# A change to a kernel

A Trainium2 kernel in raw Bass. Each change is traced through the code before it is run; then its result is given, and at the end why.

## The inputs

From the reference program:

~~~python
D_MODEL = 1024
BATCH = 1
SEQ = 512
DEPTH = 2
N_MIXERS = 2
MIX_WIDTH = D_MODEL
X_WIDTH = D_MODEL // 4
N_X_HEADS = 4
X_HEAD_DIM = X_WIDTH // N_X_HEADS
SEQ_MIX_WIDTH = MIX_WIDTH - X_WIDTH
LIN_HEAD_DIM = 128
N_LIN_HEADS = SEQ_MIX_WIDTH // LIN_HEAD_DIM
CONV_WIDTH = 4
CHUNK = 64
SB_HEAD_DIM = 64
N_SB_HEADS = SEQ_MIX_WIDTH // SB_HEAD_DIM
SB_BLOCK = 128
N_MEM = 256
D_FF = 4 * D_MODEL
EPS = 1e-6
N_A_LAYERS = (DEPTH + 1) // 2
N_B_LAYERS = DEPTH // 2
IN_A = 4 * SEQ_MIX_WIDTH + 2 * N_LIN_HEADS + X_WIDTH
IN_B = 3 * SEQ_MIX_WIDTH + X_WIDTH
DEPTH_2 = 1
HG_HEADS = 8
HG_DK = 128
HG_DV = D_MODEL // HG_HEADS
HG_KW = HG_HEADS * HG_DK
HG_VW = HG_HEADS * HG_DV
HG_CHUNK = 32
CONV_WIDTH_2 = D_MODEL
CONV_K = 31
IN_SIZES = (HG_KW, HG_KW, HG_VW, HG_VW, CONV_WIDTH_2, CONV_WIDTH_2, D_MODEL, D_MODEL)
IN_SPLITS = tuple(int(s) for s in np.cumsum(IN_SIZES)[:-1])
N_IN = sum(IN_SIZES)
PEER_HEADS = 8
PEER_NKEYS = 128
PEER_EXPERTS = PEER_NKEYS * PEER_NKEYS
def setup_inputs(seed=0):
    out = dict(first_inputs(seed))
    for name, value in second_inputs(seed + 1).items():
        if name != "x":
            out[name + "_2"] = value
    return out
def setup_inputs(seed=0):
    import zlib
    import numpy as np
    out = dict(_drawn_inputs(seed))
    spreads = {}
    factors = {'mem_norm': 3.521,
     'dt_bias_a': 8.0,
     'ada_b_2': 7.698,
     'norm1_g_2': 8.0,
     'lb_logits_2': 3.765,
     'hg_norm_g_2': 8.0,
     'conv_b_2': 64.0,
     'conv_ln_g_2': 64.0,
     'conv_ln_b_2': 64.0,
     'norm2_g_2': 40.023,
     'final_g_2': 7.812}
    for name, (base, spread) in spreads.items():
        noise = np.random.default_rng([zlib.crc32(name.encode()), seed]).standard_normal(out[name].shape)
        drawn = base * np.exp(spread * noise) if base else spread * noise
        out[name] = jnp.asarray(drawn.astype(out[name].dtype))
    for name, factor in factors.items():
        out[name] = (out[name] * factor).astype(out[name].dtype)
    return out
~~~

## The kernel

This version passes the check below. Parts that the changes do not touch are left out, as marked.

~~~python
from contextlib import ExitStack
import concourse.bass as bass
from concourse import mybir
F32 = mybir.dt.float32
F32R = mybir.dt.float32r
U32 = mybir.dt.uint32
ALU = mybir.AluOpType
ACT = mybir.ActivationFunctionType
AX_X = mybir.AxisListType.X
P = 128
SEQ = 512
D = 1024
DT = D // P
TT = SEQ // P
DEPTH = 2
XW = D // 4
# ... lines 17 to 29 left out
LEVELS = 7
HH = 8
CONV_B = 31
PH = 8
NKEY = 128
TOPK = 16
HP = 2 * PH
RING = 4
UNIT_K = 8
UNIT_N = 256
# ... lines 40 to 46 stand in the diff
class Unit:
    def __init__(self, u, src, cols, slot, load, before):
        self.u, self.src, self.cols = u, src, cols
        self.slot, self.load, self.before = slot, load, before
        self.then = None
def build(nc, a, out):
    ctx = ExitStack()
    with ctx:
        def sb(name, shape, dt=F32):
            return ctx.enter_context(nc.sbuf_tensor(name, shape, dt))
        def sem(name):
            return ctx.enter_context(nc.semaphore(name))
        ring = sb("weight_ring", [P, RING, UNIT_K * UNIT_N])
        X = sb("residual", [P, DT, SEQ])
        with nc.sbuf_tensor("split_normed", [P, DT, SEQ], F32R) as split_H:
            pass
        H = sb("normed", [P, DT, SEQ])
# ... lines 64 to 66 left out
        ARENA = 24960
        with nc.sbuf_tensor("split_arena", [P, ARENA], F32R) as split_arena:
            pass
        arena = sb("arena", [P, ARENA])
        ident = sb("ident", [P, P])
# ... lines 72 to 77 left out
        zeros = sb("zeros", [P, P])
        level_mask = sb("level_mask", [P, LEVELS, P])
# ... lines 80 to 92 left out
        memv = sb("mem_values", [P, DEPTH, 2, XW])
# ... lines 94 to 96 left out
        psum = [ctx.enter_context(nc.psum_tensor(f"bank{i}", [P, 512], F32)) for i in range(8)]
        voff = {}
        at = 0
        for name, n in VROWS:
            voff[name] = at
            at += n
        VN = at
        def vcol(name, i):
            return vec[:, voff[name] + i:voff[name] + i + 1]
        def region(off, tiles, width=SEQ):
# ... lines 107 to 112 stand in the diff
        s_mem = sem("mem_landed")
        s_vec = sem("vectors_landed")
# ... lines 115 to 118 left out
        count = {"aux": 0, "unit": 0}
        uses = [0] * 8
        units = []
        def aux(bank):
            count["aux"] += 1
            uses[bank] += 1
            return Tile(psum_full, count["aux"], bank, uses[bank])
        slot_units = [[] for _ in range(RING)]
        def unit(src, cols=UNIT_N, slots=RING):
            held = slot_units[len(units) % slots]
            u = Unit(len(units), src, cols, len(units) % slots, len(held) + 1, held[-1] if held else None)
            held.append(u)
            units.append(u)
            return u
# ... lines 133 to 138 stand in the diff
        ada_units, ada_tiles = [], []
        def follow(u):
# ... lines 141 to 146 left out
        def close_ada():
            first = ada_tiles[-1].end if ada_tiles else 0
# ... lines 149 to 151 left out
        def column_units(w, first, n, ada=False):
# ... lines 153 to 209 left out
        GH = 3
# ... lines 211 to 304 left out
        zga_units, zga_tiles = column_units(w2, Z_GA, D // UNIT_N)
        hg_sums = [aux(4 + h % 4) for h in range(HH)]
        ya_units, ya_tiles = column_units(a["w_a_2"][0], 0, D // UNIT_N)
        wo_units, wo_tiles = column_units(a["w_out_2"][0], 0, D // UNIT_N)
        split_units(ya_units + wo_units)
        norms.append(aux(4))
        key_turn = [aux(4 + i) for i in range(HP // 4)]
        SG = 2
        pq_units, pq_tiles, tok_turns, peer_scores = [], [], [], [[]]
        wq = k_major(a["peer_wq_2"][0])
# ... lines 315 to 321 stand in the diff
        peer_scores.append([aux(4 + i) for i in range(HP // 4)])
# ... lines 323 to 330 stand in the diff
        out_turn = [[aux(2 * (n % 2) + i) for i in range(2)] for n in range(TT)]
        q_f = region(0, LH)
        k_f = region(LH * SEQ, LH)
        v_f = region(2 * LH * SEQ, LH)
# ... lines 335 to 339 left out
        beta6 = arena[0:LH, A_SMALL:A_SMALL + SEQ]
        gc6 = arena[0:LH, A_SMALL + SEQ:A_SMALL + 2 * SEQ]
# ... lines 342 to 393 left out
        wide_lo = split_region(A2 + DT * SEQ, DT)
        wide_w = [split_arena[:, F2 + i * 2048:F2 + (i + 1) * 2048].rearrange("p (s n) -> p s n", n=1024) for i in range(2)]
# ... lines 396 to 411 stand in the diff
        part_u, part_f = rs[:, 0:NE].bitcast(U32), rs[:, NE:2 * NE]
# ... lines 413 to 427 stand in the diff
        rstd_ready = sem("rstd_ready")
        norm_out = sem("normed_ready")
# ... lines 430 to 479 left out
        gate2_ready = sem("output_gate_ready")
        s_keys = sem("keys_landed")
# ... lines 482 to 499 stand in the diff
            eng.wait_ge(t.sem, t.n)
        def have(eng, t):
            eng.wait_ge(bank_out[t.bank], t.use)
        def free(pe, t):
            if t.use > 1:
                pe.wait_ge(bank_out[t.bank], t.use - 1)
# ... lines 506 to 513 left out
            def link(self, ins):
                self.eng.wait_ge(self.s, self.mark(ins))
            def wait(self, n):
                self.eng.wait_ge(self.s, n)
        def bc_mid(ap, n):
            return ap.unsqueeze(1).to_broadcast([ap.shape[0], n, ap.shape[1]])
        def bc_last(ap, n):
            return ap.unsqueeze(2).to_broadcast([ap.shape[0], ap.shape[1], n])
# ... lines 522 to 536 left out
        for name, _ in VROWS:
# ... lines 538 to 540 left out
        for name, n in VROWS:
            r = 0
            while r < n:
                j, p0 = divmod(voff[name] + r, P)
# ... lines 545 to 550 stand in the diff
            sp.dma_start(x_rows, a["x"].rearrange("o (t p) d -> p (o t) d", p=P)).then_inc(s_x, 16)
            sp.dma_start(mem_rows, a["mem"].rearrange("o (t p) d -> p (o t) d", p=P)).then_inc(s_mem, 16)
            def load(u):
                if u.before:
                    sp.wait_ge(half_done, 2 * (u.before.u + 1))
                sp.dma_start(ring[:, u.slot, 0:u.src.shape[1] * u.cols].rearrange("p (k n) -> p k n", n=u.cols),
                             u.src).then_inc(landed[u.slot], 16)
            def load_mlp(l):
                up, down = k_major(a["w_up"][l]), k_major(a["w_down"][l])
                with sp.Fori(0, QUARTERS) as i:
                    for j, u in enumerate(mlps[l]["units"]):
                        src = (up[:, :, bass.ds(i * (4 * UNIT_N) + j * UNIT_N, UNIT_N)] if j < 4 else
                               down[:, bass.ds(i * QT, QT), (j - 4) * UNIT_N:(j - 3) * UNIT_N])
                        sp.wait_ge(half_done, i * 16 + 2 * (u.before.u + 1))
                        sp.dma_start(ring[:, u.slot, :].rearrange("p (k n) -> p k n", n=UNIT_N),
                                     src).then_inc(landed[u.slot], 16)
# ... lines 567 to 579 left out
            for n in range(TT):
                have(sp, out_turn[n][0])
                have(sp, out_turn[n][1])
                sp.dma_start(out[0, n * P:(n + 1) * P, :], h_tok[:, n, :]).then_inc(stored, 16)
            sp.wait_ge(stored, 16 * TT)
        @block.gpsimd
        def _(pool):
# ... lines 587 to 608 left out
            for u in ada_units:
                if u.layer == 0:
                    pool.wait_ge(landed[u.slot], 16 * u.load)
                    pool.tensor_tensor(raw(u), raw(u), bc_last(c_col[:], UNIT_N), ALU.mult).then_inc(mod_scaled, 1)
# ... lines 613 to 623 left out
            def split_half(u, h, w, waits, at):
                part = raw(u)[:, :, h * P:(h + 1) * P]
                hi, lo = [x[:, (u.split + h) % w[0].shape[1], :].rearrange("p (k n) -> p k n", n=P) for x in w]
                for s_, v in waits:
                    pool.wait_ge(s_, v)
                pool.tensor_tensor(hi, part, bc_mid(ones[:], DT), ALU.mult).then_inc(split_hi, 1)
                pool.wait_ge(split_hi, at)
                pool.tensor_tensor(lo, part, f32(hi), ALU.subtract).then_inc(split_ready, 1)
# ... lines 632 to 647 left out
            for h in range(HH):
                for lv in range(LEVELS):
                    half = 1 << lv
# ... lines 651 to 655 left out
                    mid = b[:, :, half - 1:half].to_broadcast([P, SEQ // (2 * half), half])
                    pool.tensor_tensor(dif[:, :, 0:half], mid, b[:, :, 0:half], ALU.subtract)
                    pool.tensor_tensor(dif[:, :, half:], b[:, :, half:], mid, ALU.subtract).then_inc(h_sub, 1)
# ... lines 659 to 662 left out
            for i, u in enumerate(ya_units + wo_units):
                for h in range(2):
                    t = hg[HH - 1]["o"]
# ... lines 666 to 699 stand in the diff
            def norm_sum(t, width=SEQ, sq=None):
                i = nrm[0]
                nrm[0] += 1
                free(pe, t)
                for k in range(DT):
                    pe.wait_ge(sq_ready, DT * i + k + 1)
                    m = pe.matmul(psum[t.bank][:, 0:width], ones[:], sq[:, k, :] if sq is not None else
# ... lines 707 to 709 left out
                    else:
                        m.then_inc(psum_full, 1)
            def block_of(u, k, c, n=P):
                return ring[:, u.slot, k * u.cols + c:k * u.cols + c + n]
            def project(us, tiles, rhs, width=SEQ, ready=None):
                for j, u in enumerate(us):
                    pe.wait_ge(landed[u.slot], 16 * u.load)
                    for h in range(2):
# ... lines 718 to 724 left out
                        m.then_inc(half_done, 1)
                    modulation(u.then)
            def modulation(u):
# ... lines 728 to 734 left out
                for h in range(2):
                    pe.matmul(psum[t.bank][:, c + h:c + h + 1], mod_part[u.layer][:, u.ada % 2, h * P:(h + 1) * P], ones[:, 0:1],
                              start=True, stop=True).then_inc(half_done, 1)
# ... lines 738 to 740 left out
            def turn(t, parts):
                free(pe, t)
                at = 0
# ... lines 744 to 747 left out
                m.then_inc(psum_full, 1)
            def cross_attention(l):
                c = cross[l]
                q, kk, vv = memq_of[l], memk[:, l], memv[:, l]
                def scores(x):
                    r = slice((x % 2) * XD, (x % 2) * XD + XD)
                    for b in range(2):
# ... lines 755 to 760 left out
                        m.then_inc(psum_full, 1)
# ... lines 762 to 764 left out
                for x in range(XH):
# ... lines 766 to 777 left out
                    m.then_inc(psum_full, 1)
# ... lines 779 to 783 left out
            def split_product(u, h, w, t, a_hi, a_lo, ready):
                hi, lo = [x[:, (u.split + h) % w[0].shape[1], :].rearrange("p (k n) -> p k n", n=P) for x in w]
# ... lines 786 to 850 left out
            for g, d in enumerate(delta):
                heads = range(g * GH, (g + 1) * GH)
# ... lines 853 to 1031 left out
            def hgrn_kv(h):
# ... lines 1033 to 1038 left out
                m.then_inc(psum_full, 1)
            def hgrn_out(h):
# ... lines 1041 to 1050 left out
                m.then_inc(psum_full, 1)
# ... lines 1052 to 1055 left out
            for h in range(HH):
                def gate(k):
                    u, t = zg_units[h // 2], zg_tiles[h]
                    if k == 0:
                        pe.wait_ge(landed[u.slot], 16 * u.load)
                        free(pe, t)
                    m = pe.matmul(psum[t.bank][:], block_of(u, k, (h % 2) * P), H[:, k, :], start=k == 0, stop=k == DT - 1)
                    if k == DT - 1:
                        m.then_inc(half_done, 1)
# ... lines 1065 to 1068 left out
                m.then_inc(psum_full, 1)
                if h:
                    hgrn_kv(h - 1)
                for lv in range(LEVELS):
# ... lines 1073 to 1079 left out
                    m.then_inc(psum_full, 1)
# ... lines 1081 to 1091 left out
            for us, tiles, hi, lo, base in ((ya_units, ya_tiles, split_H, mixed_lo, IN_MIXED),
                                            (wo_units, wo_tiles, merged_hi, merged_lo, IN_MERGED)):
                for j, t in enumerate(tiles):
# ... lines 1095 to 1097 left out
                    split_product(u, h, wide_w, t, hi, lo, lambda k: pe.wait_ge(in_split, base + k + 1) if j == 0 else None)
# ... lines 1099 to 1102 left out
            def key_scores(n, i):
                t = peer_scores[n][i]
                free(pe, t)
                for x in pq_tiles[4 * i:4 * i + 4]:
                    have(pe, x)
                for j in range(4):
                    m = pe.matmul(blk(psum[t.bank], j), blk(pq_f[:, 4 * i + j, :], n), blk(keys_t, 4 * i + j), start=True,
                                  stop=True)
# ... lines 1111 to 1117 stand in the diff
                        for i in range(2):
# ... lines 1119 to 1143 stand in the diff
                if n + 2 < TT:
                    for i in range(HP // 4):
                        key_scores(n + 2, i)
            norm_sum(norms[5])
            for n in range(TT):
                for i in range(2):
                    for j in range(4):
                        if n == 0:
                            normed(4 * i + j)
                    turn(out_turn[n][i], [blk(H[:, 4 * i + j, :], n) for j in range(4)])
        @block.scalar
        def _(act):
# ... lines 1156 to 1163 left out
            def norm_scale(t, src, ready, width=SEQ, scale=1.0 / D, sq=None):
# ... lines 1165 to 1176 left out
                act.activation(rstd[:, 0, 0:width], rstd[:, 0, 0:width], ACT.Exp, scale=-0.5).then_inc(rstd_ready, 1)
            def head_scale(tiles, base, src, scale, ready=None, tail=None):
                def finish(i):
# ... lines 1180 to 1186 left out
                    act.activation(rstd[:, i % 2, :], rstd[:, i % 2, :], ACT.Exp, scale=-0.5).then_inc(hr_ready, 1)
# ... lines 1188 to 1194 left out
            def take(t, dst, func=ACT.Copy, width=SEQ, rows=slice(0, P)):
                full(act, t)
                act.activation(dst, psum[t.bank][rows, 0:width], func).then_inc(bank_out[t.bank], 1)
# ... lines 1198 to 1215 left out
            def mlp(l):
                m = mlps[l]
                for k in range(DT):
                    act.wait_ge(norm_out, DT * pre_mlp[l] + k + 1)
                    act.activation(in_hi[:, k, :], H[:, k, :], ACT.Copy).then_inc(in_high, 1)
# ... lines 1221 to 1338 left out
            for h in range(SH):
                if h + 1 < SH:
                    logs(h + 1)
                for j, t in enumerate(stick[h]["sum"]):
# ... lines 1343 to 1345 left out
                    act.activation(attn_f[:, TT * (h % 2) + j, j * P:], psum[t.bank][:, j * P:],
                                   ACT.Exp).then_inc(bank_out[t.bank], 1)
# ... lines 1348 to 1354 left out
            act.activation(lb[:], lb[:], ACT.Exp).then_inc(lb_exp, 1)
# ... lines 1356 to 1376 left out
            act.activation(rstd[:, 1, :], psum[ln_mean.bank][:], ACT.Copy, scale=1.0 / D).then_inc(bank_out[ln_mean.bank], 1)
# ... lines 1378 to 1389 left out
            for h in range(HH):
                e = hg[h]
                for lv in range(LEVELS):
                    act.wait_ge(h_sub, h * (LEVELS + 1) + lv + 1)
                    act.activation(h_dif[:, lv % 2, :], h_dif[:, lv % 2, :], ACT.Exp).then_inc(h_exp, 1)
# ... lines 1395 to 1400 left out
                act.activation(h_eb, hb_f[:, h, :], ACT.Exp).then_inc(h_tail, 1)
# ... lines 1402 to 1410 left out
            for k, t in enumerate(zga_tiles):
                take(t, zga_f[:, k, :], ACT.Sigmoid)
# ... lines 1413 to 1418 left out
                act.wait_ge(merged, k + 1)
                act.activation(merged_hi[:, k, :], sqb[:, k % 2, :], ACT.Copy).then_inc(in_high, 1)
# ... lines 1421 to 1427 stand in the diff
                    for n in range(TT):
# ... lines 1429 to 1447 stand in the diff
                take(out_turn[n][0], h_tok[:, n, 0:512])
        @block.vector
        def _(dve):
# ... lines 1451 to 1453 left out
            def take(t, dst, width=SEQ, rows=slice(0, P)):
                full(dve, t)
                dve.tensor_copy(dst, psum[t.bank][rows, 0:width]).then_inc(bank_out[t.bank], 1)
# ... lines 1457 to 1462 left out
            def normalize_split(gain, hi, lo, base):
                nrm[0] += 1
                dve.wait_ge(rstd_ready, nrm[0])
                for k in range(DT + 1):
# ... lines 1467 to 1469 left out
                    if k:
                        dve.wait_ge(in_high, base + k)
                        dve.tensor_tensor(lo[:, k - 1, :], H[:, k - 1, :], f32(hi[:, k - 1, :]), ALU.subtract).then_inc(
                            in_split, 1)
            def add_branch(gain):
# ... lines 1475 to 1477 left out
                for k in range(DT + 1):
# ... lines 1479 to 1481 left out
                    if k:
                        ch.wait(marks[k - 1])
                        dve.tensor_tensor(X[:, k - 1, :], X[:, k - 1, :], Y[:, k - 1, :], ALU.add).then_inc(x_ready, 1)
            def sum_modulation(u):
                if u.layer:
                    dve.wait_ge(landed[u.slot], 16 * u.load)
                    dve.tensor_tensor(raw(u), raw(u), bc_last(c_col[:], UNIT_N), ALU.mult).then_inc(mod_scaled, 1)
                dve.wait_ge(mod_scaled, u.ada + 1)
                if u.ada >= 2:
                    dve.wait_ge(half_done, 2 * (ada_units[u.ada - 2].u + 1))
                dve.tensor_reduce(mod_part[u.layer][:, u.ada % 2, :], raw(u).rearrange("p k n -> p n k"), AX_X,
                                  ALU.add).then_inc(mod_sum, 1)
            def keep_modulation(layer):
                t = ada_tiles[layer]
                full(dve, t)
                dve.tensor_tensor(ada[:].rearrange("p a k -> p (a k)")[:, t.first:t.end], psum[t.bank][:, 0:t.end - t.first],
                                  vec[:, voff["ada_b_2"] + t.first:voff["ada_b_2"] + t.end], ALU.add).then_inc(
                    bank_out[t.bank], 1)
            def mlp(l):
                m = mlps[l]
                ch.link(dve.memset(Y[:, :, :], 0.0))
                if l == 0:
                    dve.sem_inc(up_ready, 2)
                with dve.Fori(0, QUARTERS) as i:
# ... lines 1506 to 1511 left out
                    for k, t in enumerate(m["down_tiles"]):
                        dve.wait_ge(t.sem, i * 16 + t.n)
                        dve.tensor_tensor(Y[:, k, :], Y[:, k, :], psum[t.bank][:], ALU.add).then_inc(bank_out[t.bank], 1)
# ... lines 1515 to 1570 left out
            for lv in range(LEVELS):
# ... lines 1572 to 1574 left out
                s3, d3 = chunks(src), chunks(dst)
# ... lines 1576 to 1593 left out
            for g, d in enumerate(delta):
                heads = range(g * GH, (g + 1) * GH)
# ... lines 1596 to 1818 left out
            for h in range(HH):
# ... lines 1820 to 1825 left out
                dve.tensor_tensor(chunks(score), chunks(psum[t.bank]), bc_mid(ident[:], TT), ALU.mult).then_inc(
                    bank_out[t.bank], 1)
                def pairs(lv):
                    half = 1 << lv
# ... lines 1830 to 1838 left out
                    dve.tensor_tensor(v[0][:, :, half:], v[3][:, :, half:], v[1][:, :, half:], ALU.mult).then_inc(h_pairs, 1)
# ... lines 1840 to 1868 left out
            for k, t in enumerate(ya_tiles):
# ... lines 1870 to 1873 left out
                part = sqb[:, k % 2, :]
                dve.tensor_tensor(part, psum[t.bank][:], zga_f[:, k, :], ALU.mult).then_inc(bank_out[t.bank], 1)
                have(dve, t)
                dve.tensor_tensor(part, part, yb_f[:, k, :], ALU.add).then_inc(merged, 1)
# ... lines 1878 to 1880 left out
            for k, t in enumerate(wo_tiles):
                full(dve, t)
                dve.scalar_tensor_tensor(X[:, k, :], psum[t.bank][:], ada[:, 2, k:k + 1], X[:, k, :], ALU.mult,
                                         ALU.add).then_inc(bank_out[t.bank], 1)
            modulate(1)
            s3 = score_s.rearrange("p (i c) -> p i c", c=P)
            left_keys = work_a.rearrange("p (i c) -> p i c", c=P)
            left_sums = work_a.rearrange("p (h c) -> p h c", c=TOPK * TOPK)
            sums = work_b
            def best16(groups, val, idx, src, left):
                for lo in (0, 8):
                    cur = src if lo == 0 else left
# ... lines 1893 to 1917 stand in the diff
                hit4 = sums.rearrange("p (h k x) -> p h k x", k=TOPK, x=TOPK)
                for side, dst in ((0, e_first), (1, e_second)):
                    ch.link(dve.tensor_scalar(part_u[:, es], pos2, 4 if side == 0 else 15, None,
                                              ALU.logical_shift_right if side == 0 else ALU.bitwise_and))
                    ch.link(dve.tensor_copy(part_f[:, es], part_u[:, es]))
# ... lines 1923 to 1999 stand in the diff
                        k = 4 * i + j
# ... lines 2001 to 2006 stand in the diff
            normalize(X, H, lambda k: vcol("final_g_2", k))
            for n in range(TT):
                take(out_turn[n][1], h_tok[:, n, 512:1024])
_INS = ["x", "mem", "mem_norm", "norm_pre_mix", "norm_post_mix", "norm_pre_mlp", "norm_post_mlp", "w_in_a", "conv_w_a",
        "a_log_a", "dt_bias_a", "onorm_a", "w_in_b", "w_mem_kv", "w_out", "w_up", "w_down", "c_2", "ada_w_2", "ada_b_2",
        "norm1_g_2", "w_in_2", "lb_logits_2", "hg_norm_g_2", "w_a_2", "conv_w_2", "conv_b_2", "conv_ln_g_2",
        "conv_ln_b_2", "w_b_2", "w_out_2", "norm2_g_2", "peer_wq_2", "peer_keys_2", "peer_u_2", "peer_v_2", "final_g_2"]
def kernel(**inputs):
    import numpy as np
    import concourse.bacc as bacc
# ... lines 2017 to 2024 stand in the diff
    build(nc, aps, out)
    return run(nc, [arrays], core_ids=[0]).results[0]["out"]
~~~

## The check

Each version is built for the chip and then run in the instruction-level simulator with its race detector on. The run must end, and the outputs must be finite and agree with the reference within bounds. A version can fail by a data race, a semaphore race, a deadlock, NaN or inf, wrong values, a read of memory that it has not written, or a refusal by the build. The simulator fills memory that was never written with NaN and refuses most reads of bytes that still belong to an earlier tile.

## Change 1, to the kernel above

~~~diff
--- before.py
+++ after.py
@@ -40,7 +40,12 @@
 QUARTERS = 4
 QT = FF // P // QUARTERS
 HALVES = 4
-GATHER = 16
+GROUP = 4
+NE = PH * TOPK
+NROW = TT * NE
+NGRP = NROW // GROUP
+BLK_GRP = NE // GROUP
+EARLY = 64
 class Tile:
     def __init__(self, sem, n, bank, use):
         self.sem, self.n, self.bank, self.use = sem, n, bank, use
@@ -107,6 +112,7 @@
             return arena[:, off:off + tiles * width].rearrange("p (t n) -> p t n", n=width)
         landed = [sem(f"weights_landed{i}") for i in range(RING)]
         half_done = sem("half_unit_done")
+        row_done = sem("row_summed")
         psum_full = sem("psum_full")
         bank_out = [sem(f"bank_read{i}") for i in range(8)]
         s_x = sem("x_landed")
@@ -133,6 +139,9 @@
         def half_tile(u, half, bank):
             uses[bank] += 1
             return Tile(half_done, 2 * u.u + half + 1, bank, uses[bank])
+        def row_tile(n, bank):
+            uses[bank] += 1
+            return Tile(row_done, NE * (n + 1), bank, uses[bank])
         def k_major(w):
             return w.rearrange("(k p) n -> p k n", p=P)
         ADA_N = 6 * D // P
@@ -315,7 +324,7 @@
         for g in range(PH // SG):
             for j in range(SG * g, SG * (g + 1)):
                 pq_units.append(unit(wq[:, :, UNIT_N * j:UNIT_N * (j + 1)], slots=2))
-                pq_tiles += [half_tile(pq_units[-1], h, (2 * j + h) % 4) for h in range(2)]
+                pq_tiles += [half_tile(pq_units[-1], h, (2 * j + h) % 4 if g < 2 else 2 + h) for h in range(2)]
             if g == 0:
                 tok_turns = [[aux(2 * (n % 2) + i) for i in range(2)] for n in range(TT)]
             peer_scores[0].append(aux(4 + g))
@@ -323,8 +332,8 @@
         peer_back = []
         row_sums = []
         for n in range(TT):
-            row_sums.append([aux(i) for i in range(2)])
-            peer_back.append([aux(2 + i) for i in range(2)])
+            row_sums.append([row_tile(n, 2 * (n % 2) + i) for i in range(2)])
+            peer_back.append([aux(2 * (n % 2) + i) for i in range(2)])
             if n + 2 < TT:
                 peer_scores.append([aux(4 + i) for i in range(HP // 4)])
         norms.append(aux(4))
@@ -396,16 +405,16 @@
         mod_gain = sb("modulated_gain", [P, 2, DT])
         pq_f = region(0, HP)
         key_rows = arena[:, F2:F2 + HP * P].rearrange("p (i d) -> p i d", d=P)
-        rows = arena[:, HP * SEQ:HP * SEQ + GATHER * D].rearrange("p (s d) -> p s d", d=D)
+        h_flat = H[:, :, :].rearrange("p a n -> p (a n)")
+        row_slots = [arena[:, HP * SEQ + i * 2 * D:HP * SEQ + (i + 1) * 2 * D] for i in range(8)] + [
+            ring[:, 0, :], ring[:, 1, :], h_flat[:, 0:2 * D], h_flat[:, 2 * D:4 * D]]
         keys_t, score_s = ring[:, 2, :], ring[:, 3, :]
         work_a, work_b = [memk[:, i, :, :].rearrange("p t n -> p (t n)") for i in range(2)]
         h_tok = Y[:, :, :].rearrange("p a n -> p (a n)").rearrange("p (t d) -> p t d", d=D)
-        y_acc = H[:, :, :].rearrange("p a n -> p (a n)").rearrange("p (t d) -> p t d", d=D)
         tk = sqb[:, :, :].rearrange("p a n -> p (a n)")
         top_v = tk[:, 0:HP * TOPK].rearrange("p (i k) -> p i k", k=TOPK)
         top_i = tk[:, HP * TOPK:2 * HP * TOPK].bitcast(U32).rearrange("p (i k) -> p i k", k=TOPK)
         top_f = tk[:, 2 * HP * TOPK:3 * HP * TOPK].rearrange("p (i k) -> p i k", k=TOPK)
-        NE = PH * TOPK
         best = tk[:, 3 * HP * TOPK:3 * HP * TOPK + NE].rearrange("p (h k) -> p h k", k=TOPK)
         pos_u = tk[:, 3 * HP * TOPK + NE:3 * HP * TOPK + 2 * NE].bitcast(U32).rearrange("p (h k) -> p h k", k=TOPK)
         rs = rstd[:, :, :].rearrange("p a n -> p (a n)")
@@ -413,15 +422,12 @@
         e_first, e_second = rs[:, 2 * NE:3 * NE], rs[:, 3 * NE:4 * NE]
         gates = [rs[:, (4 + i) * NE:(5 + i) * NE] for i in range(2)]
         experts = [rs[:, (6 + i) * NE:(7 + i) * NE].bitcast(U32) for i in range(2)]
-        expert_w = sb("expert_weight", [P, NE])
         iota16 = sb("iota16", [P, TOPK])
         iota_i = sb("iota16_int", [P, TOPK], mybir.dt.int32)
-        row_ids = sb("row_ids", [P, 2, TOPK], U32)
-        dots = sb("dots", [P, TOPK])
-        row_w = sb("row_weights", [P, TOPK])
-        y_sum = y_acc[:, 2, :]
-        diag = y_acc[:, 3, :].rearrange("p (k c) -> p k c", c=P)
-        gate_pass = sb("gate_pass", [P, 1])
+        dots = sb("dots", [P, 4, GROUP])
+        row_act = sb("row_gelu", [P, 4, GROUP])
+        y_sum = memv[:, :, :, :].rearrange("p l t w -> p (l t w)")
+        diag = [sb("row_diagonals", [P, GROUP, P]), level_mask[:, 0:GROUP, :]]
         gate_sum = sb("gate_sum", [P, 2, PH])
         sq_ready = sem("square_ready")
         sq_used = sem("square_summed")
@@ -482,18 +488,11 @@
         id_ready = sem("expert_ids_ready")
         soft_in = sem("gate_logits_ready")
         soft_out = sem("gate_exp_ready")
-        row_landed = [sem(f"row_landed{i}") for i in range(GATHER)]
-        ids_copied = sem("row_ids_copied")
-        pass_done = sem("slots_passed")
-        row_free = sem("row_free")
-        odd_free = sem("odd_row_free")
+        row_landed = [sem(f"row_landed{i}") for i in range(len(row_slots))]
         diag_ready = sem("diagonals_ready")
-        dots_taken = sem("dots_kept")
-        w_copied = sem("expert_weights_copied")
-        act_in = sem("expert_dots_ready")
-        act_out = sem("expert_gelu_ready")
-        y_ready = sem("expert_sum_ready")
-        y_taken = sem("expert_sum_taken")
+        dot_ready = sem("row_dot_ready")
+        gelu_ready = sem("row_gelu_ready")
+        gate_norm = sem("gates_normalized")
         gates_act = sem("gate_logs_ready")
         tok_exp = sem("token_decay_ready")
         def full(eng, t):
@@ -545,6 +544,28 @@
                 m = min(n - r, P - p0)
                 row_parts.append((vec_rows[p0:p0 + m, j, :], row_src[name][r:r + m, :]))
                 r += m
+        slot_of, held, fill = [], [], []
+        holder = [None] * len(row_slots)
+        filled = [0] * len(row_slots)
+        for r in range(NROW):
+            s = r % 8 if r < EARLY else (r - EARLY) % len(row_slots)
+            slot_of.append(s)
+            held.append(holder[s])
+            holder[s] = r
+            filled[s] += 1
+            fill.append(filled[s])
+        search_at = {}
+        for g, at in ((1, 0), (2, 5), (3, 9)):
+            search_at[0, g] = (at, 2)
+        for g in range(PH // SG):
+            search_at[1, g] = (14 + 4 * g, 2)
+            for n in range(2, TT):
+                search_at[n, g] = (BLK_GRP * (n - 1) + 8 * g, 1)
+        PIECES = 8
+        search_end = {k: at + PIECES // pace - 1 for k, (at, pace) in search_at.items()}
+        exp_after = {e + 1: k for k, e in search_end.items()}
+        scores_after = {13: 1, **{BLK_GRP * (n - 1): n for n in range(2, TT)}}
+        norm_after = {e + 3: k for k, e in search_end.items()}
         block = ctx.enter_context(nc.Block())
         @block.sync
         def _(sp):
@@ -666,34 +687,17 @@
                     split_half(u, h, wide_w, ((landed[u.slot], 16 * u.load),
                                               (bank_out[t.bank], t.use) if i == 0 else (half_done, 2 * u.u + h - 1)),
                                u.split + h + 1)
-            pool.memset(gate_pass[:], 0.0).then_inc(pass_done, 1)
-            phase = 0
-            for n in range(TT):
-                for table in (a["peer_u_2"][0], a["peer_v_2"][0]):
-                    if phase % 2 == 0 and n:
-                        pool.wait_ge(odd_free, PH + n * NE // 2)
-                    with pool.Fori(0, PH // 2) as i:
-                        pool.wait_ge(pass_done, i * 9 + (phase * 36 + 1))
-                        pool.wait_ge(id_ready, i + (n * (PH // 2) + 1))
-                        pool.tensor_tensor(gate_pass[:], zeros[:, 0:1], zeros[:, 0:1], ALU.add).then_inc(pass_done, 1)
-                        for half in range(2):
-                            ch2 = pool.tensor_copy(row_ids[:, half, :],
-                                                   experts[n % 2][:, bass.ds(i * (2 * TOPK) + half * TOPK, TOPK)])
-                            ch2.then_inc(ids_copied, 1)
-                            for k in range(TOPK):
-                                if k % 4 == 0:
-                                    if k == 0:
-                                        pool.wait_ge(ids_copied, i * 2 + (phase * PH + half + 1))
-                                    pool.wait_ge(row_free, i * (2 * TOPK) + (phase * NE + half * TOPK + k + 4))
-                                    if phase % 2:
-                                        pool.wait_ge(odd_free, i * TOPK + (n * NE // 2 + half * TOPK // 2 + k // 2 + 2))
-                                    pool.wait_ge(pass_done, i * 9 + (phase * 36 + half * 4 + k // 4 + 2))
-                                    pool.tensor_tensor(gate_pass[:], zeros[:, 0:1], zeros[:, 0:1], ALU.add).then_inc(
-                                        pass_done, 1)
-                                pool.indirect_dma_start(rows[:, k, :], None, table,
-                                                        bass.IndirectOffsetOnAxis(ap=row_ids[:, half, k:k + 1], axis=0)
-                                                        ).then_inc(row_landed[k], 16)
-                    phase += 1
+            for r in range(NROW):
+                n, c = divmod(r, NE)
+                if c % (SG * TOPK) == 0:
+                    pool.wait_ge(id_ready, n * (PH // SG) + c // (SG * TOPK) + 1)
+                if held[r] is not None:
+                    pool.wait_ge(row_done, held[r] + 1)
+                elif slot_of[r] >= 8:
+                    pool.wait_ge(half_done, 2 * (pq_units[-1].u + 1))
+                pool.indirect_dma_start(row_slots[slot_of[r]], None, a["peer_uv"],
+                                        bass.IndirectOffsetOnAxis(ap=experts[n % 2][:, c:c + 1], axis=0)
+                                        ).then_inc(row_landed[slot_of[r]], 16)
         @block.tensor
         def _(pe):
             nrm = [0]
@@ -1111,7 +1115,26 @@
                 m.then_inc(psum_full, 1)
             for t in key_turn:
                 have(pe, t)
-            for g in range(PH // SG):
+            def sum_rows(i):
+                n = i // BLK_GRP
+                pe.wait_ge(diag_ready, GROUP * (i + 1))
+                if i % BLK_GRP == 0:
+                    for t in row_sums[n]:
+                        free(pe, t)
+                for j in range(GROUP):
+                    r = GROUP * i + j
+                    for t, c in zip(row_sums[n], (0, 512)):
+                        m = pe.matmul(psum[t.bank][:], diag[i % 2][:, j, :], row_slots[slot_of[r]][:, D + c:D + c + 512],
+                                      start=r % NE == 0, stop=r % NE == NE - 1)
+                    m.then_inc(row_done, 1)
+            def query_tile(x):
+                u, h, t = pq_units[x // 2], x % 2, pq_tiles[x]
+                pe.wait_ge(landed[u.slot], 16 * u.load)
+                free(pe, t)
+                for k in range(DT):
+                    m = pe.matmul(psum[t.bank][:], block_of(u, k, h * P), H[:, k, :], start=k == 0, stop=k == DT - 1)
+                m.then_inc(half_done, 1)
+            for g in range(2):
                 project(pq_units[SG * g:SG * (g + 1)], pq_tiles[2 * SG * g:2 * SG * (g + 1)], H, ready=normed if g == 0 else None)
                 if g == 0:
                     for n in range(TT):
@@ -1119,25 +1142,18 @@
                             turn(tok_turns[n][i], [blk(H[:, 4 * i + j, :], n) for j in range(4)])
                 key_scores(0, g)
             pre[0] += 1
+            for i in range(2 * SG * 2):
+                sum_rows(i)
+                query_tile(2 * SG * 2 + i)
+                if i % (2 * SG) == 2 * SG - 1:
+                    key_scores(0, 2 + i // (2 * SG))
             for i in range(HP // 4):
                 key_scores(1, i)
-            pe.sem_inc(odd_free, PH)
             for n in range(TT):
-                for t in row_sums[n]:
-                    free(pe, t)
-                    pe.matmul(psum[t.bank][:], zeros[:], level_mask[:, 0:TT, :].rearrange("p l c -> p (l c)"), start=True, stop=False)
-                with pe.Fori(0, PH) as i:
-                    for k in range(1, TOPK, 2):
-                        if k == 1:
-                            pe.wait_ge(diag_ready, i + (n * PH + 1))
-                        pe.wait_ge(row_landed[k], i * 16 + 16 * ((2 * n + 1) * PH + 1))
-                        for t, c in zip(row_sums[n], (0, 512)):
-                            m = pe.matmul(psum[t.bank][:], diag[:, k // 2, :], rows[:, k, c:c + 512], start=False, stop=False)
-                        m.then_inc(odd_free, 1)
-                pe.wait_ge(y_ready, n + 1)
-                for t, c in zip(row_sums[n], (0, 512)):
-                    pe.matmul(psum[t.bank][:], ident[:], y_acc[:, 0, c:c + 512], start=False, stop=False)
-                    pe.matmul(psum[t.bank][:], ident[:], y_acc[:, 1, c:c + 512], start=False, stop=True).then_inc(psum_full, 1)
+                for i in range(max(BLK_GRP * n, 2 * SG * 2) + (n > 0), BLK_GRP * (n + 1)):
+                    sum_rows(i)
+                if n + 1 < TT:
+                    sum_rows(BLK_GRP * (n + 1))
                 for i in range(2):
                     have(pe, row_sums[n][i])
                     turn(peer_back[n][i], [y_sum[:, (4 * i + j) * P:(4 * i + j + 1) * P] for j in range(4)])
@@ -1421,7 +1437,11 @@
             norm_scale(norms[4], X, lambda eng, k: have(eng, wo_tiles[k]))
             for i, t in enumerate(key_turn):
                 take(t, keys_t[:, 512 * i:512 * (i + 1)])
-            for g in range(PH // SG):
+            def gate_exp(n, g):
+                es = slice(SG * g * TOPK, SG * (g + 1) * TOPK)
+                act.wait_ge(soft_in, n * (PH // SG) + g + 1)
+                act.activation(gates[n % 2][:, es], gates[n % 2][:, es], ACT.Exp).then_inc(soft_out, 1)
+            for g in range(2):
                 for i in range(2 * SG * g, 2 * SG * (g + 1)):
                     take(pq_tiles[i], pq_f[:, i, :])
                 if g == 0:
@@ -1429,19 +1449,33 @@
                         for i in range(2):
                             take(tok_turns[n][i], h_tok[:, n, 512 * i:512 * (i + 1)])
                 take(peer_scores[0][g], score_s[:, 512 * g:512 * (g + 1)])
-            for n in range(TT + 1):
-                if n:
-                    act.wait_ge(soft_in, 4 * n)
-                    act.activation(gates[(n - 1) % 2], gates[(n - 1) % 2], ACT.Exp).then_inc(soft_out, 1)
-                if 0 < n < TT:
-                    act.wait_ge(id_ready, 4 * n)
-                    for i, t in enumerate(peer_scores[n]):
-                        take(t, score_s[:, 512 * i:512 * (i + 1)])
-                if n:
-                    act.wait_ge(act_in, n)
-                    act.activation(expert_w[:], expert_w[:], ACT.Gelu).then_inc(act_out, 1)
-                    for i, t in enumerate(row_sums[n - 1]):
-                        take(t, y_sum[:, 512 * i:512 * (i + 1)])
+            gate_exp(0, 0)
+            for i in range(NGRP):
+                act.wait_ge(dot_ready, GROUP * (i + 1))
+                act.activation(row_act[:, i % 4, :], dots[:, i % 4, :], ACT.Gelu).then_inc(gelu_ready, 1)
+                if i < 4 * SG:
+                    x = 4 * SG + i
+                    take(pq_tiles[x], pq_f[:, x, :])
+                    if i % (2 * SG) == 2 * SG - 1:
+                        g = 2 + i // (2 * SG)
+                        take(peer_scores[0][g], score_s[:, 512 * g:512 * (g + 1)])
+                if i in exp_after:
+                    gate_exp(*exp_after[i])
+                if i in scores_after:
+                    n = scores_after[i]
+                    act.wait_ge(id_ready, n * (PH // SG))
+                    for x, t in enumerate(peer_scores[n]):
+                        take(t, score_s[:, 512 * x:512 * (x + 1)])
+                if i % BLK_GRP == 0 and i:
+                    for x, t in enumerate(row_sums[i // BLK_GRP - 1]):
+                        if x == 0 and i > BLK_GRP:
+                            for b in peer_back[i // BLK_GRP - 2]:
+                                full(act, b)
+                        take(t, y_sum[:, 512 * x:512 * (x + 1)])
+            for b in peer_back[TT - 2]:
+                full(act, b)
+            for x, t in enumerate(row_sums[TT - 1]):
+                take(t, y_sum[:, 512 * x:512 * (x + 1)])
             log_exp_table()
             norm_scale(norms[5], X, lambda eng, k: eng.wait_ge(x_ready, 4 * DT + 1))
             for n in range(TT):
@@ -1893,25 +1927,33 @@
                     for i in range(groups):
                         ch.mark(dve.max(val[:, i, lo:lo + 8], cur[:, i, :]))
                     m = ch.n
+                    if groups > 2:
+                        yield
                     for i in range(groups):
                         ch.wait(m - groups + 1 + i)
                         ch.mark(dve.max_index(idx[:, i, lo:lo + 8], val[:, i, lo:lo + 8], cur[:, i, :]))
                         if lo == 0:
                             ch.mark(dve.match_replace(left[:, i, :], val[:, i, lo:lo + 8], cur[:, i, :], -3.0e38))
                     ch.wait(ch.n)
+                    if groups > 2 and lo == 0:
+                        yield
             def search(n, g):
                 halves = slice(2 * SG * g, 2 * SG * (g + 1))
                 heads = slice(SG * g, SG * (g + 1))
                 es = slice(SG * g * TOPK, SG * (g + 1) * TOPK)
                 ne = SG * TOPK
-                best16(2 * SG, top_v[:, halves, :], top_i[:, halves, :], s3[:, halves, :], left_keys)
+                have(dve, peer_scores[n][g])
+                yield from best16(2 * SG, top_v[:, halves, :], top_i[:, halves, :], s3[:, halves, :], left_keys)
                 ch.link(dve.tensor_copy(top_f[:, halves, :], top_i[:, halves, :]))
                 pair = top_v[:, halves, :].rearrange("p (h s) k -> p h s k", s=2)
                 grid = [P, SG, TOPK, TOPK]
+                yield
                 ch.link(dve.tensor_tensor(sums.rearrange("p (h x y) -> p h x y", x=TOPK, y=TOPK),
                                           pair[:, :, 0, :].unsqueeze(3).to_broadcast(grid),
                                           pair[:, :, 1, :].unsqueeze(2).to_broadcast(grid), ALU.add))
-                best16(SG, best[:, heads, :], pos_u[:, heads, :], sums.rearrange("p (h c) -> p h c", c=TOPK * TOPK), left_sums)
+                yield from best16(SG, best[:, heads, :], pos_u[:, heads, :], sums.rearrange("p (h c) -> p h c", c=TOPK * TOPK),
+                                  left_sums)
+                yield
                 pos2 = pos_u[:, heads, :].rearrange("p h k -> p (h k)")
                 ids = top_f[:, halves, :].rearrange("p (h s) k -> p h s k", s=2)
                 hit = sums.rearrange("p (e x) -> p e x", x=TOPK)
@@ -1923,77 +1965,20 @@
                     ch.link(dve.tensor_tensor(hit, bc_mid(iota16[:], ne), bc_last(part_f[:, es], TOPK), ALU.is_equal))
                     ch.link(dve.tensor_tensor(hit4, hit4, ids[:, :, side, :].unsqueeze(2).to_broadcast(grid), ALU.mult))
                     ch.link(dve.tensor_reduce(dst[:, es], hit, AX_X, ALU.add))
+                    yield
                 ch.link(dve.scalar_tensor_tensor(e_first[:, es], e_first[:, es], float(NKEY), e_second[:, es], ALU.mult,
                                                  ALU.add))
                 dve.tensor_copy(experts[n % 2][:, es], e_first[:, es]).then_inc(id_ready, 1)
                 dve.tensor_tensor(gates[n % 2][:, es].rearrange("p (h k) -> p h k", k=TOPK), best[:, heads, :],
                                   best[:, heads, 0:1].to_broadcast([P, SG, TOPK]), ALU.subtract).then_inc(soft_in, 1)
-            for t in tok_turns[0] + tok_turns[1] + tok_turns[2] + tok_turns[3]:
-                have(dve, t)
-            dve.sem_inc(row_free, GATHER)
-            have(dve, peer_scores[0][0])
-            search(0, 0)
-            def row_dots(n, first, count):
-                phase = 2 * n
-                with dve.Fori(0, count) as i:
-                    dve.wait_ge(dots_taken, i + (n * PH + first + 1))
-                    for k in range(TOPK):
-                        dve.wait_ge(row_landed[k], i * 16 + 16 * (phase * PH + first + 1))
-                        dve.tensor_tensor_reduce(rows[:, k, :], rows[:, k, :], h_tok[:, n, :], 1.0, 0.0, ALU.mult, ALU.add,
-                                                 dots[:, k:k + 1]).then_inc(row_free, 1)
-                    dve.wait_ge(row_free, i * TOPK + (GATHER + phase * NE + (first + 1) * TOPK))
-                    dve.tensor_scalar(expert_w[:, bass.ds(i * TOPK + first * TOPK, TOPK)], dots[:], 1.0, None,
-                                      ALU.mult).then_inc(dots_taken, 1)
-            dve.sem_inc(dots_taken, 1)
-            for n in range(TT):
-                if n:
-                    row_dots(n, 0, PH)
-                else:
-                    at = 0
-                    for g in range(1, PH // SG):
-                        row_dots(n, at, SG * g - 1 - at)
-                        at = SG * g - 1
-                        have(dve, peer_scores[0][g])
-                        search(0, g)
-                    row_dots(n, at, PH - at)
-                dve.wait_ge(dots_taken, PH * (n + 1) + 1)
-                dve.sem_inc(act_in, 1)
-                g3 = gates[n % 2].rearrange("p (h k) -> p h k", k=TOPK)
-                dve.wait_ge(soft_out, n + 1)
-                ch.link(dve.tensor_reduce(gate_sum[:, 0, :], g3, AX_X, ALU.add))
-                ch.link(dve.reciprocal(gate_sum[:, 1, :], gate_sum[:, 0, :]))
-                ch.link(dve.tensor_tensor(g3, g3, bc_last(gate_sum[:, 1, :], TOPK), ALU.mult))
-                if n:
-                    for t in row_sums[n - 1]:
-                        have(dve, t)
-                ch.link(dve.memset(y_acc[:, 0:2, :], 0.0))
-                dve.wait_ge(act_out, n + 1)
-                ch.link(dve.tensor_tensor(expert_w[:], expert_w[:], gates[n % 2], ALU.mult))
-                phase = 2 * n + 1
-                for g in range(PH // SG):
-                    with dve.Fori(0, SG) as i:
-                        at = GATHER + phase * NE + g * SG * TOPK
-                        dve.wait_ge(row_free, i * TOPK + at)
-                        dve.tensor_scalar(row_w[:], expert_w[:, bass.ds(i * TOPK + g * SG * TOPK, TOPK)], 1.0, None,
-                                          ALU.mult).then_inc(w_copied, 1)
-                        dve.wait_ge(w_copied, i + (n * PH + g * SG + 1))
-                        dve.wait_ge(odd_free, i * (TOPK // 2) + (PH + (n * PH + g * SG) * TOPK // 2))
-                        dve.tensor_tensor(diag, bc_mid(ident[:], TOPK // 2),
-                                          bc_last(row_w[:].rearrange("p (k two) -> p k two", two=2)[:, :, 1], P),
-                                          ALU.mult).then_inc(diag_ready, 1)
-                        for k in range(0, TOPK, 2):
-                            dve.wait_ge(row_free, i * TOPK + (at + k - 2))
-                            dve.wait_ge(row_landed[k], i * 16 + 16 * (phase * PH + g * SG + 1))
-                            part = y_acc[:, k // 2 % 2, :]
-                            dve.scalar_tensor_tensor(part, rows[:, k, :], row_w[:, k:k + 1], part, ALU.mult, ALU.add).then_inc(
-                                row_free, 2)
-                    if n + 1 < TT:
-                        if g == 0:
-                            for t in peer_scores[n + 1]:
-                                have(dve, t)
-                        search(n + 1, g)
-                dve.wait_ge(row_free, GATHER + (phase + 1) * NE)
-                dve.sem_inc(y_ready, 1)
+            def normalize_gates(n, g):
+                heads = slice(SG * g, SG * (g + 1))
+                g3 = gates[n % 2].rearrange("p (h k) -> p h k", k=TOPK)[:, heads, :]
+                dve.wait_ge(soft_out, n * (PH // SG) + g + 1)
+                ch.link(dve.tensor_reduce(gate_sum[:, 0, heads], g3, AX_X, ALU.add))
+                ch.link(dve.reciprocal(gate_sum[:, 1, heads], gate_sum[:, 0, heads]))
+                ch.link(dve.tensor_tensor(g3, g3, bc_last(gate_sum[:, 1, heads], TOPK), ALU.mult))
+            def add_rows(n):
                 for i, t in enumerate(peer_back[n]):
                     full(dve, t)
                     for j in range(4):
@@ -2001,6 +1986,41 @@
                         m = dve.scalar_tensor_tensor(blk(X[:, k, :], n), blk(psum[t.bank], j), ada[:, 5, k:k + 1],
                                                      blk(X[:, k, :], n), ALU.mult, ALU.add)
                     m.then_inc(bank_out[t.bank], 1)
+            def diagonals(i):
+                n, c = divmod(GROUP * i, NE)
+                dve.wait_ge(gelu_ready, i + 1)
+                if i >= 2:
+                    dve.wait_ge(row_done, GROUP * (i - 1))
+                for j in range(GROUP):
+                    dve.tensor_scalar(diag[i % 2][:, j, :], ident[:], row_act[:, i % 4, j:j + 1],
+                                      gates[n % 2][:, c + j:c + j + 1], ALU.mult, ALU.mult).then_inc(diag_ready, 1)
+            for t in tok_turns[0] + tok_turns[1] + tok_turns[2] + tok_turns[3]:
+                have(dve, t)
+            for _ in search(0, 0):
+                pass
+            normalize_gates(0, 0)
+            walk = iter(())
+            for i in range(NGRP):
+                for j in range(GROUP):
+                    r = GROUP * i + j
+                    row = row_slots[slot_of[r]][:, 0:D]
+                    dve.wait_ge(row_landed[slot_of[r]], 16 * fill[r])
+                    dve.tensor_tensor_reduce(row, row, h_tok[:, r // NE, :], 1.0, 0.0, ALU.mult, ALU.add,
+                                             dots[:, i % 4, j:j + 1]).then_inc(dot_ready, 1)
+                    if j == 0 and i:
+                        diagonals(i - 1)
+                    if i in norm_after and j == 1:
+                        normalize_gates(*norm_after[i])
+                    if i % BLK_GRP == 2 and i > BLK_GRP and j == 1:
+                        add_rows(i // BLK_GRP - 1)
+                    for (n, g), (at, pace) in search_at.items():
+                        if at <= i <= search_end[n, g]:
+                            if i == at and j == 0:
+                                walk = search(n, g)
+                            if j % 2 == 1 and (pace == 2 or j == 1):
+                                next(walk, None)
+            diagonals(NGRP - 1)
+            add_rows(TT - 1)
             for t in peer_back[TT - 1]:
                 have(dve, t)
             dve.sem_inc(x_ready, 1)
@@ -2017,8 +2037,9 @@
     from concourse.bass_utils import run_bass_kernel_spmd as run
     nc = bacc.Bacc("TRN2", target_bir_lowering=False, num_devices=1)
     arrays, aps = {}, {}
-    for name in _INS:
-        arr = np.ascontiguousarray(inputs[name])
+    tables = {"peer_uv": np.concatenate([inputs["peer_u_2"][0], inputs["peer_v_2"][0]], axis=1)}
+    for name in [n for n in _INS if n not in ("peer_u_2", "peer_v_2")] + ["peer_uv"]:
+        arr = np.ascontiguousarray(tables[name] if name in tables else inputs[name])
         arrays["in_" + name] = arr
         aps[name] = nc.dram_tensor("in_" + name, arr.shape, F32, kind="ExternalInput").ap()
     out = nc.dram_tensor("out", (1, SEQ, D), F32, kind="ExternalOutput").ap()
~~~

### Trace

1. Hunks in order.
- Constants: GATHER goes. GROUP=4, NE=128, NROW=512, NGRP=128, BLK_GRP=32, EARLY=64.
- `row_done` and `row_tile` are added. The tile's target is NE*(n+1), on banks 2*(n%2)+i.
- Query tiles with g>=2 move to banks 2 and 3. `row_sums` and `peer_back` share banks 0,1 for even n and 2,3 for odd n.
- Buffers: 12 row slots of 2048 floats (8 in the arena, ring 0 and 1, two in H). `dots` and `row_act` are [P,4,4]. `y_sum` lies on `memv`. `diag` is a new tensor plus `level_mask[:, 0:4]`.
- Semaphores: the old pass/free/odd set goes; `dot_ready`, `gelu_ready`, `gate_norm` come.
- Build-time tables: `slot_of`, `held`, `fill`, `search_at`, `exp_after`, `scores_after`, `norm_after`.
- GpSimd: an unrolled gather of joined u|v rows.
- PE: `sum_rows` and `query_tile`, interleaved.
- ACT: a loop over 128 groups with Gelu, takes and exps.
- DVE: `search` becomes a generator; dots, diagonals, gates and `add_rows` are interleaved.
- Host: `peer_uv` is made by concatenation.

2. Space and shapes. `row_diagonals` adds 2048 B, and `dots` plus `row_act` add 128 B. Gone are `expert_w` 512, `row_ids` 128, `dots` 64, `row_w` 64 and `gate_pass` 4. By these tensor sizes the net growth is 1404 B per partition; the full total cannot be formed from the printed lines. Arena slots end at 8192 + 8*2048 = 24576, within ARENA = 24960. `memv` holds 2*2*256 = 1024 floats, the size of `y_sum`. A `peer_uv` row is 2048 floats, the size of a slot.

3. Can a gather overwrite a slot still in use? Row 8 takes slot 0, held by row 0, and issues `pool.wait_ge(row_done, held[r] + 1)` = 1. The increment sits on the row's last matmul. PE reached it through `diag_ready`, which follows the dot over that row's first half. Row 64 takes slot 0, held by row 56. Row 72 takes slot 8 (ring 0) with no holder and waits `half_done` for the last query unit. PE matmuls complete in program order, so ring 0, ring 1 and H have been read by then, the token turns included. Row 511 takes (511-64)%12 = 3, which has a holder. Closed.

4. Does the generator finish in its budget? `best16` with four groups yields twice for lo=0 and once for lo=8. Then come one yield before `sums`, none in the two-group `best16`, one after it, and one per side. That is 7 yields, so 8 pieces. Pace 2 gives 2 calls in each of 4 groups; pace 1 gives 1 call in each of 8. Both give 8. Ends for block 0 are groups 3, 8, 12; for block 1 they are 17, 21, 25, 29; block 2 ends at 39 to 63. Each precedes its first gathered group (8, 16, 24, then 32 onward).

5. Groups 0 to 7, can they stall? PE `sum_rows(0)` waits `diag_ready` 4. DVE `diagonals(0)` runs at group 1, j=0, after `gelu_ready` 1, and ACT needs only `dot_ready` 4. PE then runs `query_tile(8)` on bank 2, and ACT takes it after Gelu 0. `key_scores(0, 2)` follows i=3 and ACT takes it after its fourth group. DVE asks for it at group 5, when `diagonals(3)` was issued at group 4. No cycle here.

6. Small rings. `row_act[:, i % 4]` is rewritten by Gelu i after `dot_ready` 4(i+1); DVE issued `diagonals(i-4)` three groups before those dots. `diag[i % 2]` is guarded by `row_done` GROUP*(i-1), which covers group i-2. For gates, (0,1) ends at 3, ACT exps at 4 and DVE normalises at 6, before `diagonals(8)`. These hold.

7. Scores for block 1. PE runs `key_scores(1, i)` after group 7, before its n loop. ACT takes them at i=13 after `id_ready` 4, and `search(0,3)` ended at 12. DVE starts `search(1,0)` at 14, with `dot_ready` 56 already given. This closes.

8. Scores for block 2: do ACT and PE agree on the order at the block boundary? `scores_after = {13: 1, **{BLK_GRP * (n - 1): n ...}}` gives {13:1, 32:2, 64:3}. At i=32 ACT first runs Gelu 32. Next comes `if i in scores_after`: `act.wait_ge(id_ready, 8)`, met since (1,3) ended at group 29, then `take(t, score_s...)` for `peer_scores[2]`. Only after that does it reach `if i % BLK_GRP == 0 and i`, which takes `row_sums[0]`. `take` begins with `full(act, t)`, which for `peer_scores[2]` waits on `psum_full` for that tile's number.

9. PE for n=0: `sum_rows` 8 to 31, then `sum_rows(32)`, then `have(pe, row_sums[n][i])`, then the turn into `peer_back[0]`, and after both turns `if n + 2 < TT: key_scores(n + 2, i)`. So the matmuls for `peer_scores[2]` stand behind `have(pe, row_sums[0][0])`. That waits `bank_out[0]` at the tile's use, given only by ACT's take of `row_sums[0][0]`, which stands behind the take of `peer_scores[2][0]`.

10. Could either wait be met otherwise? `psum_full` counts aux tiles in order. `peer_scores[2]` is numbered after `peer_back[0]`, whose turns PE has not issued, so the count stays short. On bank 0 the last earlier uses are query and token tiles; groups g>=2 use banks 2 and 3. The next bank 0 use is `peer_back[0][0]`, read by DVE `add_rows(0)` at group 34 only when full. So `bank_out[0]` stays one short. ACT waits for PE and PE for ACT.

11. Was this order sound before? The old ACT loop took `peer_scores[1]` with `row_sums[0]`, and `key_scores(1, ...)` stood before PE's n loop. The new table shifts block 2's scores onto the boundary of block 0's sums while PE keeps its late place. i=64 has the same shape.

12. What DVE does meanwhile: `search(2, 0)` starts at group 32 and its `have(dve, peer_scores[2][0])` also never passes. GpSimd then stalls on `row_done`. No engine can break the cycle.

13. Weighing. The cycle at group 32 holds on every schedule. The reuse checked ahead of it (slots, gates, `diag`, `row_act`) is ordered. Older readers of `memv` and `level_mask` lie in omitted lines and earlier phases, with no printed sign of a clash. The forecast is a deadlock between ACT's `full` on `peer_scores[2][0]` and PE's `have` on `row_sums[0][0]`.

Verdict before the run: it deadlocks (chance of passing: 3 in 100).

### Result

The version deadlocked.

~~~text
DeadlockException: Deadlock detected!
simulate(): machine quiescent with 16 timeline(s) still parked — deadlock:
  core 0 I-10750: parked on SemWait { wait: SyncWait { sync_type: semaphore, id: 193, ant_name: Some("diagonals_ready"), wait_mode: sem_ge_imm, wait_value: Some(132), wait_reg: None }, receive_overhead_ns: 12 }
  core 0 I-13971: parked on SemWait { wait: SyncWait { sync_type: semaphore, id: 194, ant_name: Some("row_dot_ready"), wait_mode: sem_ge_imm, wait_value: Some(132), wait_reg: None }, receive_overhead_ns: 8 }
  core 0 I-18288: parked on SemWait { wait: SyncWait { sync_type: semaphore, id: 111, ant_name: Some("bank_read4"), wait_mode: sem_ge_imm, wait_value: Some(110), wait_reg: None }, receive_overhead_ns: 7 }
[cut]
~~~

## Trying a fix

`diagonals_ready` 132 is PE in `sum_rows(32)`, `row_dot_ready` 132 is ACT before Gelu 32, and `bank_read4` 110 is DVE in the `have` that opens `search(2, 0)`. That `have` stands at group 32, j = 1, after two of that group's four dots, so the count stays at 130. ACT therefore never reaches its take, and `diagonals(32)`, due at group 33, is never issued. Setting `search_at[n, g]` to start at 32 set this off; step 12 saw only its consequence. Behind it lies the cycle of steps 8 and 9. A repair must take the scores after `row_sums`, and begin the search after the group whose Gelu precedes that take. Moving both table entries does this without disturbing PE's order, and the formulas mend block 3 at group 64 too.

~~~diff
--- before.py
+++ after.py
@@ -561,9 +561,9 @@
             search_at[1, g] = (14 + 4 * g, 2)
             for n in range(2, TT):
-                search_at[n, g] = (BLK_GRP * (n - 1) + 8 * g, 1)
+                search_at[n, g] = (BLK_GRP * (n - 1) + 8 * g + 4, 2)
         PIECES = 8
         search_end = {k: at + PIECES // pace - 1 for k, (at, pace) in search_at.items()}
         exp_after = {e + 1: k for k, e in search_end.items()}
-        scores_after = {13: 1, **{BLK_GRP * (n - 1): n for n in range(2, TT)}}
+        scores_after = {13: 1, **{BLK_GRP * (n - 1) + 1: n for n in range(2, TT)}}
         norm_after = {e + 3: k for k, e in search_end.items()}
         block = ctx.enter_context(nc.Block())
~~~

DVE now passes groups 32 to 35 without the scores. PE gets `diagonals(32)`, ACT drains `row_sums[0]` at 32, PE turns and issues `key_scores(2, i)`, and ACT takes them at 33. `search(2, 0)` asks at 36. Four groups at pace 2 give eight calls, so the ends stay 39, 47, 55 and 63, and the exp and normalise tables are unchanged. No space is added. The main risk is a race or wrong value that the deadlock hid, in left-out uses of reused buffers. Chance of passing: 77 in 100.

The patched version passed the check.

The run confirms that the two moved table entries together let the program end with right values; neither was run alone, so the cycle of steps 8 and 9 is inferred, and the patched version was not run on a chip. The patch cures the fault. It gives up the one-piece-a-group pace in blocks 2 and 3. "DVE now passes groups 32 to 35 without the scores" goes one group too far: `diagonals(34)`, in group 35, waits for `gelu_ready` 35, which stands behind ACT's take of the scores at group 33. This closes because PE needs only `diagonals(32)`, from group 33, to go on and issue the scores. "A repair must take the scores after `row_sums`" is too strong: issuing `key_scores(n + 2, i)` before PE's `have`, with the `aux` numbers reordered, would also break the cycle of steps 8 and 9. With ACT's take left at group 32, the search would still have to start later, since ACT needs all four dots of group 32 before that take.

## Why change 1 failed

The deciding rule comes from the code and the message: a queue stopped at a wait never issues the increment behind it. Before the change, for n from 1, ACT took `peer_scores[n]` ahead of its wait for `act_in` n, and DVE asked for them only after block n - 1's `dve.sem_inc(act_in, 1)`. The Trainium skill's page on TensorE gives ScalarE and VectorE strict FIFO queues, so a chip would hang too (not run).

The trace in hindsight. The outcome was reached by a cycle that execution never gets to. Step 8, "At i=32 ACT first runs Gelu 32", is false, since two of that group's dots are never issued. Step 10, "ACT waits for PE and PE for ACT", and step 13's pair `full` and `have` fail with it: both engines stop before those waits. Step 12 names the true wait but treats it as a consequence. Step 7 tested this spacing for block 1, scores at 13 and search at 14; steps 8 to 12 never did so for 32 and 32. The traced cycle is, by the code, a real second fault in the order of issue. The patched version has neither cycle.

To carry over. When searches, score takes and row sums are interleaved by group tables, count for each block how many increments an engine has issued at its blocking wait, down to the inner index, and compare that with what the supplier needs first; a block with a one-group gap does not vouch for one with none.
